# A change to a kernel

A Trainium2 kernel in raw Bass. Each change is traced through the code before it is run; then its result is given, and at the end why.

## The inputs

From the reference program:

~~~python
D_MODEL = 1024
BATCH = 1
SEQ = 256
DEPTH = 1
HEAD_DIM = 64
N_HEADS_A = 8
N_KV_A = 2
GQA_GROUP = N_HEADS_A // N_KV_A
N_HEADS_B = 8
WIDTH_A = N_HEADS_A * HEAD_DIM
WIDTH_B = N_HEADS_B * HEAD_DIM
KV_WIDTH_A = N_KV_A * HEAD_DIM
IN_WIDTH = WIDTH_A + 2 * KV_WIDTH_A + 3 * WIDTH_B
D_FF = 2816
CONV_WIDTH = 3
GRID_W = 64
ROPE_THETA = 10000.0
ROPE_AXIS_DIM = HEAD_DIM // 2
Q_BLOCK = 128
DIL_BLOCK = 64
DILATED_PATTERNS = ((128, 1), (512, 4), (2048, 16))
NORM_EPS = 1e-6
NEG_INF = -1e30
DEPTH_2 = 2
CTX_LEN = 256
ATT_HEADS = 8
ATT_HEAD_DIM = 64
ATT_QK_DIM = ATT_HEADS * 2 * ATT_HEAD_DIM
ATT_V_DIM = ATT_HEADS * 2 * ATT_HEAD_DIM
ROPE_BASE = 10000.0
ROPE_PAIRS = ATT_HEAD_DIM // 4
SSD_D_INNER = 2 * D_MODEL
SSD_HEAD_DIM = 64
SSD_HEADS = SSD_D_INNER // SSD_HEAD_DIM
SSD_GROUPS = 8
SSD_STATE = 128
SSD_CONV = 5
SSD_CHUNK = 128
SSD_CONV_DIM = SSD_D_INNER + 2 * SSD_GROUPS * SSD_STATE
D_FF_2 = 4 * D_MODEL
N_BRANCH = 2
N_MOD = 6
_drawn_inputs = setup_inputs
def setup_inputs(seed=0):
    out = dict(first_inputs(seed))
    for name, value in second_inputs(seed + 1).items():
        if name != "x":
            out[name + "_2"] = value
    return out
def setup_inputs(seed=0):
    import zlib
    import numpy as np
    out = dict(_drawn_inputs(seed))
    spreads = {}
    factors = {'conv_b': 4.52,
     'norm_mix_g_2': 4.553,
     'conv_b_2': 8.0,
     'ssd_d_2': 8.0,
     'ssd_norm_g_2': 7.683,
     'lambda_q1_2': 4.79,
     'lambda_k1_2': 8.0,
     'lambda_q2_2': 8.0,
     'lambda_k2_2': 8.0,
     'attn_subln_g_2': 8.0}
    for name, (base, spread) in spreads.items():
        noise = np.random.default_rng([zlib.crc32(name.encode()), seed]).standard_normal(out[name].shape)
        drawn = base * np.exp(spread * noise) if base else spread * noise
        out[name] = __import__('jax').numpy.asarray(drawn.astype(out[name].dtype))
    for name, factor in factors.items():
        out[name] = (out[name] * factor).astype(out[name].dtype)
    return out
~~~

## The kernel

This version passes the check below. Parts that the changes do not touch are left out, as marked.

~~~python
from contextlib import ExitStack, contextmanager
import numpy as np
import concourse.bass as bass
from concourse import mybir
F32 = mybir.dt.float32
F32R = mybir.dt.float32r
ALU = mybir.AluOpType
ACT = mybir.ActivationFunctionType
AX = mybir.AxisListType
P = 128
SEQ = 256
T = 2 * SEQ
D = 1024
KT = D // P
LT = SEQ // P
# ... lines 16 to 24 left out
GROUPS = 8
# ... lines 26 to 30 left out
YT = SSD_IN // P
N_MOD = 48
SLOTS = 4
SLAB = 2048
C_Z, C_X, C_B, C_C, C_DT, C_GA, C_GS = 3072, 5120, 7168, 8192, 9216, 9280, 10304
def shape_constants():
# ... lines 37 to 49 left out
    col = np.tile(np.arange(64, dtype=np.float32), 4)
# ... lines 51 to 70 left out
    def skip(self, sem, k=1):
        self.n[sem.name] = self.n.get(sem.name, 0) + k
# ... lines 73 to 77 left out
    def made(self, sem, k=1):
        self.skip(sem, k)
        return sem, k
    def need(self, sem, k=1):
        self.skip(sem, k)
        return sem, self.value(sem)
# ... lines 84 to 97 left out
def two_blocks(nc, a, const, out):
    with ExitStack() as ctx:
        def sb(name, shape):
            return ctx.enter_context(nc.sbuf_tensor(name, shape, F32))
        def sem(name):
            return ctx.enter_context(nc.semaphore(name))
# ... lines 104 to 106 left out
        AT, n_work = {}, 0
        with ExitStack() as plain:
            def work(name, *shape):
# ... lines 110 to 112 left out
                return plain.enter_context(nc.sbuf_tensor(name, [P, *shape], F32))
            xT = work("xT", KT, T)
            hT = work("hT", KT, T)
            ring = work("ring", SLOTS, SLAB)
            big1 = work("big1", 8192)
            big2 = work("big2", 8192)
            mid_v = work("mid_v", 4096)
            mid_o = work("mid_o", 4096)
            mid_a = work("mid_a", 4096)
        R = ctx.enter_context(nc.sbuf_tensor("rounded", [P, n_work], F32R))
        def view(buf, at, *dims):
            n = int(np.prod(dims))
            flat = buf[:, at:at + n]
            if len(dims) == 1:
                return flat
            if len(dims) == 2:
                return flat.rearrange("p (a b) -> p a b", a=dims[0])
            return flat.rearrange("p (a b c) -> p a b c", a=dims[0], b=dims[1])
# ... lines 131 to 164 left out
        def col(name, j=0):
            return V[:, rows[name] + j:rows[name] + j + 1]
# ... lines 167 to 206 left out
        tile_ready = sem("tile_ready")
        act_freed = sem("act_freed")
        dve_freed = sem("dve_freed")
        turned = sem("turned")
        turned_freed = sem("turned_freed")
# ... lines 212 to 215 left out
        squares, mean_sq, rms_ready, scaled = map(sem, ("squares", "mean_sq", "rms_ready", "scaled"))
# ... lines 217 to 235 left out
        split_ready = sem("split_ready")
        round_ready = sem("round_ready")
        hi_ready = sem("hi_ready")
        lo_ready = sem("lo_ready")
# ... lines 240 to 247 left out
        slab_loaded, slab_freed, slab_used, first_slab, up_slabs = [], [], [], {}, []
# ... lines 249 to 268 left out
        raw1 = view(big1, 0, 14, SEQ)
        sq1 = view(big2, 18 * SEQ, 14, SEQ)
        v1 = view(mid_v, 0, LT, 640)
        rot1 = view(big1, 14 * SEQ, 3, 2 * SEQ)
        o1 = view(mid_o, 0, LT, D)
        mix1 = view(mid_a, 0, KT, SEQ)
        cv1 = view(big2, 0, 2, 2, SEQ)
        qT = [view(big1, 0, KT, T), view(big1, 0, KT, SEQ)]
        kT = view(big1, KT * T, KT, T)
        v2 = view(mid_v, 0, TT, D)
# ... lines 279 to 281 left out
        prob = view(big2, 0, 2, 2 * T)
        amat = view(big2, 4 * T, 2, T)
        amatT = view(big2, 6 * T, 2, T)
        atmp = view(big2, 8 * T, 2, T)
        yg = [view(big2, 0, YT, T), view(big2, 0, YT, SEQ)]
        merged = [view(mid_a, 0, KT, T), view(mid_a, 0, KT, SEQ)]
        gs = xT
        x_back = [view(big2, KT * T, KT, T), view(big2, KT * T, KT, SEQ)]
        y_diag = view(K, 9 * P, TT, P)
        def slabs_at(*names):
            return [AT[name] + n * SLAB for name in names for n in range(2)]
        mix_at = [slabs_at("big2"), [AT["mid_a"] + SLAB, AT["big1"] + SLAB] + slabs_at("big2")]
        first_q = [slabs_at("mid_v"), [AT["mid_a"] + SLAB, AT["mid_a"]]]
        gate_at = [slabs_at("big2"), [AT["big1"] + 2 * SLAB, AT["mid_v"]] + slabs_at("big2")]
# ... lines 296 to 301 stand in the diff
        att_hi, att_lo = by_layer("big1", KT), by_layer("big1", KT, KT * T)
        EARLY_Y = [5, 8]
        def places(*spans):
            return [AT[name] + at for name, first, end, step in spans for at in range(first, end, step)]
        y_hi_at = [places(("big1", 1536, 2560, T), ("big1", 6656, 8192, T), ("big1", 0, 1536, T), ("big1", 2560, 6656, T)),
                   places(("big1", 1536, 2560, SEQ), ("big1", 6656, 7680, SEQ), ("big1", 0, 1536, SEQ), ("big1", 2560, 3072, SEQ))]
        y_lo_at = [places(("mid_a", 0, 2048, T), ("mid_v", 3072, 3584, T), ("mid_a", 2048, 4096, T), ("mid_v", 0, 3072, T),
                          ("mid_v", 3584, 4096, T)),
                   places(("mid_a", 2048, 4096, SEQ), ("mid_a", 0, 2048, SEQ))]
        def y_hi(l, f):
            return view(R, y_hi_at[l][f], T if l == 0 else SEQ)
        def y_lo(l, f):
            return view(R, y_lo_at[l][f], T if l == 0 else SEQ)
        hs_hi, hs_lo = view(R, AT["mid_o"], KT, T), view(R, AT["hT"], KT, T)
        def half_hi(s):
            return AT["ring"] + s * SLAB + SLAB // 2
        def group_hi(s, q):
            return half_hi(s) if q < 2 else AT["xT"] + (q - 2) * SLAB
        back = [view(mid_o, 0, KT, T), view(mid_o, 0, KT, SEQ)]
        merged_hi, merged_lo = by_layer("hT", KT), by_layer("mid_o", KT)
        hm_hi = [view(R, AT["mid_v"], KT, T), view(R, AT["mid_v"], KT, SEQ)]
        hm_lo = view(R, AT["hT"], KT, T)
        ffn_hi, ffn_lo = view(R, AT["big1"], FFT, SEQ), view(R, AT["big2"] + 8 * SEQ, FFT, SEQ)
        up_at = slabs_at("mid_o") + [AT["mid_a"]]
        up_rest_at = [AT["mid_a"] + SLAB, AT["mid_v"] + SLAB, AT["big1"] + 3 * SLAB]
        down_at = [AT["mid_o"] + SLAB, AT["mid_a"], AT["mid_a"] + SLAB, AT["mid_o"]]
        last_gate = nc.dram_tensor("last_gate", (KT, P), F32, kind="Internal").ap()
        last_x, res = view(mid_v, SLAB, LT, D), view(mid_v, 0, LT, D)
# ... lines 330 to 374 left out
        def _(sp):
            c = Counts(sp)
            done = slab_freed
            loaded = [0] * SLOTS
            total = [0]
            def booked(freed_at, n=1, used_at=None):
                s = len(done) % SLOTS
                loaded[s] += 16 * n
                slab_loaded.append((slot_loaded[s], loaded[s]))
                done.append(freed_at)
                slab_used.append(used_at or freed_at)
# ... lines 386 to 389 left out
            def freed(slab):
                if slab >= SLOTS:
                    sp.wait_ge(*done[slab - SLOTS])
# ... lines 393 to 408 left out
            def slabs(n, kt, width, src, tiles_done, body=SLOTS, parts=None):
                parts = parts or (lambda s, j: [(slot(s, kt, width), src(j))])
# ... lines 411 to 414 left out
                if turns >= 3:
                    slope = tiles_done(2 * body) - tiles_done(body)
                    s0 = len(done) - body
                    with sp.Fori(1, turns) as i:
                        for q in range(body):
                            s = (s0 + q) % SLOTS
                            sp.wait_ge(tile_ready, i * slope + (total[0] + tiles_done(body + q - SLOTS + 1) - slope))
                            for dst, part in parts(s, i * body + q):
                                sp.dma_start(dst, part).then_inc(slot_loaded[s], 16)
                    for j in range(body, body * turns):
                        booked((tile_ready, total[0] + tiles_done(j + 1)), len(parts(0, 0)))
                    for j in range(body * turns, n):
                        load(lambda s: parts(s, j), tiles_done(j + 1))
                total[0] += tiles_done(n)
# ... lines 429 to 436 left out
                    sp.dma_start(vstage[r % P:r % P + 1, r // P, e * HD:(e + 1) * HD],
                                 a[name].rearrange("(a b) -> a b", a=1)).then_inc(vec_loaded, 16)
            sp.dma_start(xin[:, LT:TT, :], a["ctx_2"][0].rearrange("(t p) d -> p t d", p=P)).then_inc(ctx_loaded, 16)
            slabs(1, KT, 256, None, lambda j: 2 * j, parts=lambda s, j: [
                (slot(s, KT, 256)[:, :, n * HD:(n + 1) * HD], w_in[:, :, 512 + HD * (n // 2):576 + HD * (n // 2)])
# ... lines 442 to 449 stand in the diff
                s = len(done) % SLOTS
                freed(len(done))
# ... lines 452 to 458 stand in the diff
            for n in range(KT):
                slabs(2, halves, P, lambda j: w_down[:, halves * j:halves * (j + 1), n * P:(n + 1) * P],
                      lambda j: (j + 1) // 2)
            for l in range(LAYERS):
                wi = of_layer("w_in_2", l)
                first_slab["q", l] = len(done)
# ... lines 465 to 470 left out
                first_slab["attn_o", l] = len(done)
# ... lines 472 to 474 left out
                after = [1, 2, 4, per_group]
# ... lines 476 to 484 left out
                s0 = len(done)
# ... lines 486 to 488 left out
                with sp.Fori(1, GROUPS) as g:
                    for q in range(4):
                        s = (s0 + q) % SLOTS
                        sp.wait_ge(tile_ready, g * per_group + (total[0] + after[q] - per_group))
# ... lines 493 to 538 left out
        def _(pe):
            c = Counts(pe)
            slab, tile, bank4, fences = [0], [0], [0], [0]
# ... lines 542 to 570 left out
            def mod_rows_of(n):
                w = slot(weights(), 2, D).rearrange("p k (t g q) -> p k t g q", g=4, q=32)
                done, kk = divmod(n, 4)
                if kk == 0 and done > 1:
                    pe.wait_ge(mod_copied, done - 1)
# ... lines 576 to 581 left out
            splits = [0]
            def split_weights(hi_at, lo_at, kt, width, k, place=None):
                s, n = slab[0] % SLOTS, splits[0]
                hi_at = hi_at if place is None else [place]
# ... lines 586 to 588 left out
                pe.wait_ge(*c.need(split_ready))
                return part_of_slab(hi_at, n, kt, width), part_of_slab(lo_at, n, kt, width) if lo_at else lo_slab(s, kt, width)
            def to_features(n, rhs, cols, freed, kt=KT, width=256, halves=1, loads=1, body=None,
                            rest=None, hi_at=None, lo_at=None, after=None, row_ready=None, first_at=(None, None), aside=4, first_rows=None,
                            begin=True, end=True, held=None, last_rows=None):
# ... lines 594 to 596 left out
                body = body or SLOTS * halves
                def work(j, i):
# ... lines 599 to 604 left out
                    for m in range(per_slab):
# ... lines 606 to 620 left out
                        if half == halves - 1:
                            mm.then_inc(*c.made(tile_ready))
# ... lines 623 to 625 left out
                def side_by_side():
# ... lines 627 to 630 left out
                    parts = []
                    for k in range(kt):
                        row_ready()
                        for m, b in enumerate(banks):
# ... lines 635 to 640 left out
                            if k == kt - 1:
                                mm.then_inc(*c.made(tile_ready))
# ... lines 643 to 657 left out
            def to_tokens(n, width, n_tok, freed, parts=None, hi_at=None, after=None):
                def work(j, i):
                    if parts:
                        w_hi, w_lo = split_weights(hi_at, None, KT, width, 16)
                        passes = [(parts[0], w_hi), (parts[0], w_lo), (parts[1], w_hi)]
                    else:
                        passes = [(hT, slot(weights(), KT, width))]
                    for t in range(n_tok):
                        b = tile[0] % 4
                        ring_wait(freed)
                        for k in range(KT):
                            for n_pass, (x, w) in enumerate(passes):
                                mm = pe.matmul(PS[:, b, 0:width], x[:, k, t * P:(t + 1) * P], w[:, k, :],
                                               start=(k == 0 and n_pass == 0),
                                               stop=(k == KT - 1 and n_pass == len(passes) - 1))
                        mm.then_inc(*c.made(tile_ready))
                        tile[0] += 1
                        if after:
                            after(j * n_tok + t)
                bodies(n, SLOTS, work, [(tile_ready, SLOTS * n_tok), (freed, SLOTS * n_tok)]
                       + [(q, 16) for q in slot_loaded] + [(split_ready, SLOTS)] * (parts is not None))
# ... lines 679 to 713 left out
            def one_behind(sq, cols, halves=1, first=1):
                def after(n):
                    k, half = divmod(n, halves)
                    if k >= first and half == halves - 1:
                        for done in range(0 if k == first else k - 1, k):
                            mean_square(done, sq, cols)
                return after
            def rows(n=1):
                return lambda: pe.wait_ge(*c.need(lo_ready, n))
            def turn_begin():
                c.skip(turned_freed, -4)
            def turn_end():
                pe.wait_ge(*c.need(turned_freed, 4))
            def turn(parts):
                b = 4 + bank4[0] % 4
                bank4[0] += 1
                ring_wait(turned_freed)
# ... lines 731 to 749 left out
            lat = lambda k: hT[:, k, 0:SEQ]
# ... lines 751 to 756 left out
            to_features(2, lat, SEQ, act_freed, first_rows=lambda: pe.wait_ge(*c.need(scaled)), end=False)
# ... lines 758 to 762 left out
            n_left = [min(P, n_rows - n * P) for n in range(n_stage)]
            for b in range(V_TURNS):
                turn([vstage[0:n_left[n], n, :] for n in range(4 * b, min(4 * b + 4, n_stage))])
            to_features(1, lat, SEQ, act_freed, loads=4, begin=False, end=False)
            to_tokens(1, 128, LT, act_freed)
            turn_end()
# ... lines 769 to 785 stand in the diff
                kind, hp, q = UNITS1[u]
                if u == UNITS1.index(("B", 0, 0)):
                    pe.wait_ge(*c.need(head_normed, 8))
                if u >= 2:
                    pe.wait_ge(*c.need(p_ready))
                for e in range(2):
# ... lines 792 to 837 left out
            bank4[0] = 0
            turn_begin()
            for f in range(KT):
                if f == 3:
                    pe.wait_ge(*c.need(o_done))
                if f == KT // 2:
# ... lines 844 to 852 stand in the diff
                        rest=lambda k: hm_lo[:, k, 0:SEQ], hi_at=up_at, lo_at=up_rest_at, end=False)
            splits[0] = 0
            def last_chunks(k):
                if k >= FFT - 2:
                    sem, freed_first = c.sofar(dve_freed)
                    pe.wait_ge(sem, freed_first + 1 + 2 * (k - (FFT - 2)))
            to_features(2 * KT, lambda k: ffn_hi[:, k, :], SEQ, dve_freed, kt=FFT // 2, width=P, halves=2, body=2 * KT,
                        rest=lambda k: ffn_lo[:, k, :], hi_at=down_at, after=one_behind(hT, T, 2),
                        begin=False, last_rows=last_chunks)
            for l in range(LAYERS):
                if l == 0:
                    mean_square(KT - 1, hT, T, (1, 1, 7))
                else:
                    mean_of_sums(hT, (3, 1, 7))
                c.skip(scaled, 2 * KT)
                n_half = 2 if l == 0 else 1
                q_cols = n_half * SEQ
                in_parts = dict(rest=lambda k: h_lo[:, k, 0:q_cols], hi_at=mix_at[l])
                hi = lambda k: h_hi[:, k, 0:q_cols]
                to_features(4, hi, q_cols, act_freed, row_ready=rows(), first_at=first_q[l], end=False, **in_parts)
                to_features(4, lambda k: h_hi[:, k, :], T, act_freed, rest=lambda k: h_lo[:, k, :], hi_at=mix_at[l],
                            begin=False, end=False)
# ... lines 875 to 943 left out
                to_features(4, lambda k: att_hi[l][:, k, :], q_cols, dve_freed, rest=lambda k: att_lo[l][:, k, :],
                            hi_at=mix_at[l], after=decay_sums, begin=False)
# ... lines 946 to 953 left out
                def product(n, parts=range(2), begins=False):
# ... lines 955 to 957 left out
                    if parts[0] == 0:
                        if n not in (3, 5):
                            c.skip(slot_loaded[s], 32 if q == 2 else 16)
                            pe.wait_ge(*c.need(split_ready))
# ... lines 962 to 965 left out
                        elif n in gate_before and not begins:
                            pe.wait_ge(*c.need(dve_freed))
                    width = P if q < 2 else 256
                    w_hi, w_lo = view(R, group_hi(s, q), KT, width), lo_slab(s, KT, width)
                    if n < 4:
                        m, cols = (P, q_cols) if n == 3 else (0, T)
                        for k in range(KT):
                            if begins and n == 0:
                                pe.wait_ge(*c.need(lo_ready))
# ... lines 975 to 987 left out
                    if n < 4 or parts[-1] == 1:
                        mm.then_inc(*c.made(tile_ready))
# ... lines 990 to 1068 left out
                def skip_gate(j, rows=range(KT)):
                    s, b = (s0 + j) % SLOTS, gate_bank(l, j)
                    if rows[0] == 0:
                        c.skip(slot_loaded[s], 16)
                        pe.wait_ge(*c.need(split_ready))
                        if j >= 3:
                            pe.wait_ge(*c.need(act_freed))
                        elif j == 0:
                            wait_silu(4 - l)
                        elif l == 0 or j == 2:
                            pe.wait_ge(*c.need(dve_freed))
# ... lines 1080 to 1084 left out
                    if rows[-1] == KT - 1:
                        mm.then_inc(*c.made(tile_ready))
# ... lines 1087 to 1115 left out
                pe.wait_ge(*c.need(act_freed, 3))
                to_features(KT, lambda k: y_hi(l, k), q_cols, dve_freed, kt=YT, width=P,
                            rest=lambda k: y_lo(l, k), hi_at=gate_at[l], body=KT, end=False, last_rows=lambda k: pe.wait_ge(*c.need(lo_ready)))
                c.skip(gated, KT)
                to_features(4, lambda k: merged_hi[l][:, k, :], q_cols, dve_freed, rest=lambda k: merged_lo[l][:, k, :],
                            hi_at=gate_at[l], row_ready=rows(), aside=2, begin=False, after=one_behind(out_sq[l], q_cols, first=2) if l else None)
# ... lines 1122 to 1130 left out
                def last_hidden(n):
                    def wait(k):
                        if k == 0 or k >= n - 3:
                            pe.wait_ge(*c.need(lo_ready))
                    return wait
                if l == 0:
                    for half in range(2):
                        begun = first_row if half == 0 else dict(held=dve_freed, body=HIDT // 4)
                        to_features(HIDT // 4, h_of, T, lo_ready, end=False, **h_parts, **begun)
                        to_features(KT, hid_of, T, dve_freed, kt=YT, width=P, body=KT, end=half == 1,
                                    last_rows=last_hidden(YT), **hid_parts)
                else:
# ... lines 1143 to 1148 left out
                    for n in range(2):
                        for kk in range(OUT_SLABS):
                            w_hi, w_lo = split_weights(mlp_at[l], None, OUT_KT, 512, 16)
                            for t in range(LT):
                                if n == 0 and kk == 0:
                                    pe.wait_ge(*c.need(lo_ready))
                                elif n == 0 and kk == OUT_SLABS - 1 and t == 0:
                                    pe.wait_ge(*c.need(lo_ready, 2))
# ... lines 1157 to 1163 left out
                                if kk == OUT_SLABS - 1:
                                    mm.then_inc(*c.made(tile_ready))
# ... lines 1166 to 1169 left out
        def _(act):
            c = Counts(act)
            tile, bank4, fences = [0], [2], [0]
# ... lines 1173 to 1181 left out
            def square_of_tile(k, sq, cols):
                act.wait_ge(*c.need(dve_freed))
# ... lines 1184 to 1186 left out
            def round_first(slabs, n, at):
                act.wait_ge(*slab_loaded[slabs[n]])
                act.activation(view(R, at[n], SLAB), ring[:, slabs[n] % SLOTS, :], ACT.Copy).then_inc(*c.made(round_ready))
            def unload(dst, cols, func=ACT.Copy, scale=1.0):
                b = tile[0] % 4
                tile[0] += 1
                act.wait_ge(*c.need(tile_ready))
                act.activation(dst, PS[:, b:b + 1, 0:cols], func, scale=scale).then_inc(*c.made(act_freed))
# ... lines 1195 to 1198 left out
            def round_part(n, at, slab, size=SLAB):
                act.activation(view(R, at[n % len(at)], size), ring[:, slab % SLOTS, 0:size], ACT.Copy)\
                    .then_inc(*c.made(round_ready))
            def round_slab(slabs, n, at, size=SLAB):
                if n >= len(slabs):
                    return
                act.wait_ge(*slab_loaded[slabs[n]])
                if n >= len(at):
                    act.wait_ge(*slab_used[slabs[n - len(at)]])
                round_part(n, at, slabs[n], size)
            def passed(n):
                c.skip(tile_ready, n)
                tile[0] += n
            def turned_to(dst, n, gain=None, freed=turned_freed):
                b = 4 + bank4[0] % 4
                bank4[0] += 1
                act.wait_ge(*c.need(turned))
                if gain is None:
                    act.activation(dst, PS[:, b, 0:n], ACT.Copy).then_inc(*c.made(freed))
                else:
                    act.activation(dst, PS[:, b, 0:n], ACT.Copy, scale=gain).then_inc(*c.made(freed))
            act.wait_ge(*c.need(vec_ready))
            act.activation(spare[:, 0:1], eps[:, 0:1], ACT.Sqrt)
            for t in range(LT):
                act.wait_ge(x_loaded[t], 16)
                act.activation(x_squares[:, t, :], xin[:, t, :], ACT.Square, accum_out=x_sums[:, t:t + 1])\
                    .then_inc(*c.made(act_step))
            act.wait_ge(*c.sofar(act_step))
# ... lines 1227 to 1233 stand in the diff
                act.wait_ge(small_loaded, 16 * 9 * LAYERS)
                act.activation(neg_a[:, :, :], head_in[:, :, 64:128], ACT.Exp).then_inc(*c.made(lam_exp))
                act.wait_ge(turned_freed, SETUP_TURNS)
                for e, name in enumerate(("c_2", "c_ctx_2")):
                    act.activation(craw[:, :, e], V[:, rows[name]:rows[name] + KT], ACT.Copy).then_inc(*c.made(act_step))
                act.wait_ge(*c.sofar(act_step))
                act.activation(ctan[:, :, :], craw[:, :, :], ACT.Tanh, scale=0.5).then_inc(*c.made(cond_tanh))
            def unload_head(j):
                b = tile[0] % 4
                tile[0] += 1
                act.wait_ge(*c.need(tile_ready))
                act.activation(sq1[:, j, :], PS[:, b, 0:SEQ], ACT.Square).then_inc(*c.made(head_sq))
                act.activation(raw1[:, j, :], PS[:, b, 0:SEQ], ACT.Copy).then_inc(*c.made(act_freed))
            def head_roots(n):
# ... lines 1248 to 1253 stand in the diff
            for j in range(4, 6):
# ... lines 1255 to 1264 stand in the diff
            for n in range(4, 7):
                head_roots(n)
            for t in range(LT):
                unload(v1[:, t:t + 1, P + 256:P + 512], 256)
            def exp1(u):
# ... lines 1270 to 1278 left out
            def weightsT(u, n):
# ... lines 1280 to 1282 left out
                act.activation(amatT[:, u % 2, 0:n], PS[:, 6, 0:n], ACT.Copy).then_inc(*c.made(at_ready))
            def squares_of_half(t, e):
                act.activation(view(big1, 5120, 512), o1[:, t, e * 512:(e + 1) * 512], ACT.Square,
# ... lines 1286 to 1302 left out
            c.skip(a_ready, 2)
            c.skip(o_ready, 2)
            for t in range(LT):
                act.wait_ge(o_done, n_u - LT + 1 + t)
                squares_of_half(t, 1)
            c.skip(o_done, n_u)
# ... lines 1309 to 1330 stand in the diff
                    b = (tile0 + 2 * j + e) % 4
                    act.wait_ge(*c.need(tile_ready))
                    act.activation(cv1[:, j % 2, e, :], PS[:, b, 0:SEQ], ACT.Identity, scale=col("conv_w", 44 + 22 * e + j),
                                   bias=col("conv_b", 22 * e + j)).then_inc(*c.made(conv_mid))
                round_slab(ups, 3 + j, up_at)
                if j >= FFT - 2:
                    round_slab(downs, j - (FFT - 2), down_at, down_words)
# ... lines 1338 to 1344 left out
            c.skip(dve_freed, 2 * FFT)
            for n in range(2, len(downs)):
                round_slab(downs, n, down_at, down_words)
                if n >= 5 and n % 2:
                    square_of_tile((n - 5) // 2, hT, T)
            passed(KT)
            for l in range(LAYERS):
# ... lines 1352 to 1354 left out
                s0 = first_slab["q", l]
                a0 = first_slab["attn_o", l]
# ... lines 1357 to 1371 left out
                for k in range(KT):
                    halves_of = [slice(e * SEQ, (e + 1) * SEQ) for e in range(2)]
                    act.wait_ge(*c.need(scaled, 2))
# ... lines 1375 to 1378 left out
                    ins.then_inc(*c.made(hi_ready))
# ... lines 1380 to 1445 left out
                def round_of_group(g, q):
# ... lines 1447 to 1449 left out
                    act.activation(view(R, group_hi(s, q), words), ring[:, s, 0:words], ACT.Copy).then_inc(*c.made(round_ready))
# ... lines 1451 to 1454 left out
                for k in range(KT // 2):
                    act.activation(hs_hi[:, k, :], hT[:, k, :], ACT.Copy).then_inc(*c.made(hi_ready))
                act.wait_ge(*c.need(dt_one))
                act.activation(dtx[4][:, :, :], dtx[3][:, :, :], ACT.Ln).then_inc(*c.made(dt_ln))
                for k in range(KT // 2, KT):
                    act.activation(hs_hi[:, k, :], hT[:, k, :], ACT.Copy).then_inc(*c.made(hi_ready))
# ... lines 1461 to 1465 left out
                for t in range(TT):
# ... lines 1467 to 1473 left out
                    if t == 0:
                        act.wait_ge(*c.need(dve_freed, KT // 2))
# ... lines 1476 to 1480 left out
                act.wait_ge(*c.need(dve_freed, KT // 2))
# ... lines 1482 to 1490 left out
                def middle(g, p, j):
                    act.wait_ge(*c.need(tile_ready))
# ... lines 1493 to 1500 left out
                def gate_of_z(p, b):
                    act.wait_ge(*c.need(tile_ready))
# ... lines 1503 to 1545 left out
                def round_of_gate(j):
                    s = (g0 + j) % SLOTS
                    act.wait_ge(*slab_loaded[g0 + j])
                    act.activation(view(R, half_hi(s), SLAB // 2), ring[:, s, 0:SLAB // 2], ACT.Copy).then_inc(*c.made(round_ready))
                def skip_gate(j):
                    act.wait_ge(*c.need(tile_ready))
                    act.activation(gs[:, j, 0:q_cols], PS[:, gate_bank(l, j), 0:q_cols], ACT.Tanh, scale=0.5).then_inc(*c.made(act_freed))
                def turn_of(g, p, last=None, first=False):
                    after = g + 1 < GROUPS
# ... lines 1555 to 1601 left out
                def gained(tiles):
                    for f in tiles:
                        act.activation(y_hi(l, f), yg[l][:, f, :], ACT.Copy, scale=col("ssd_norm_g_2", l * YT + f))\
                            .then_inc(*c.made(hi_ready))
# ... lines 1606 to 1658 left out
                def rests_done(n):
                    act.wait_ge(lo_ready, rests_before + n)
# ... lines 1661 to 1696 left out
                for k in range(KT):
                    act.wait_ge(*c.need(gated))
                    act.activation(merged_hi[l][:, k, :], back[l][:, k, :], ACT.Copy).then_inc(*c.made(hi_ready))
# ... lines 1700 to 1712 left out
                for k in range(KT):
                    act.wait_ge(*c.need(scaled, halves))
                    for e in range(halves):
                        r = slice(e * SEQ, (e + 1) * SEQ)
                        act.activation(hm_hi[l][:, k, r], PS[:, 5 + k % 3, r], ACT.Identity, bias=mod[:, 24 + k, e:e + 1])\
                            .then_inc(*c.made(hi_ready))
# ... lines 1719 to 1721 left out
                def square(n):
# ... lines 1723 to 1727 left out
                    act.activation(hid_hi[l][:, n:n + 1, :], PS[:, b:b + 1, 0:q_cols], ACT.Copy).then_inc(*c.made(hi_ready))
# ... lines 1729 to 1757 left out
            for t in range(LT):
# ... lines 1759 to 1767 left out
                act.activation(res[:, t, 0:512], res[:, t, 0:512], ACT.Copy, scale=s_inv[:, t:t + 1]).then_inc(*c.made(out_ready))
# ... lines 1769 to 1771 left out
        def _(dve):
# ... lines 1773 to 1778 left out
            def settle(sem=None):
                dve.wait_ge(*c.sofar(sem or dve_step))
# ... lines 1781 to 1786 left out
            def norm(gain, cols, rest=None):
# ... lines 1788 to 1797 left out
                for k in range(KT):
                    if rest and k >= 3:
                        dve.wait_ge(*taken[k - 3])
                    for e in range(-(-cols // SEQ)):
                        r = slice(e * SEQ, (e + 1) * SEQ)
                        dst = PS[:, 5 + k % 3, r] if rest else hT[:, k, r]
                        dve.scalar_tensor_tensor(out=dst, in0=xT[:, k, r], scalar=gain(k, e), in1=rstd[:, r],
                                                 op0=ALU.mult, op1=ALU.mult).then_inc(*c.made(scaled))
# ... lines 1806 to 1813 left out
            def next_tile():
                b = tile[0] % 4
                tile[0] += 1
                dve.wait_ge(*c.need(tile_ready))
# ... lines 1818 to 1830 left out
            bank4 = [2 + KT]
            def rest_of_turned(lo, hi, gain, n):
                b = 4 + bank4[0] % 4
                bank4[0] += 1
                dve.wait_ge(*c.need(hi_ready))
                dve.scalar_tensor_tensor(out=lo, in0=PS[:, b, 0:n], scalar=gain, in1=hi, op0=ALU.mult, op1=ALU.subtract)\
                    .then_inc(*c.made(turned_freed))
            def rest_of(lo, x, hi):
                dve.wait_ge(*c.need(hi_ready))
                dve.tensor_tensor(lo, x, hi, ALU.subtract).then_inc(*c.made(lo_ready))
            def copy_mods(n):
                done, kk = divmod(n, 4)
                dve.wait_ge(*c.need(mod_ready))
                if kk == 3:
                    m0 = 8 * (done % (N_MOD // 8))
                    turned_rows = mod_rows[:, done % 2, :]
                    dve.transpose(turned_rows, PS[:, 4 + done % 2, 0:256]).then_inc(*c.made(mod_copied))
# ... lines 1848 to 1861 left out
            def from_turn(dst, n, parts=1):
# ... lines 1863 to 1866 left out
                dve.tensor_copy(dst, src.rearrange("p (a b) -> p a b", a=parts) if parts > 1 else src)\
                    .then_inc(*c.made(turned_freed))
# ... lines 1869 to 1871 left out
            settle(turned_freed)
            dve.wait_ge(const_loaded, 16)
            dve.wait_ge(*c.need(rms_ready))
            step(dve.reciprocal(x_rstd, x_rms))
            settle()
            for t in range(LT):
                dve.tensor_scalar(x_diag[:, t, :], ident, x_rstd[:, t:t + 1], None, ALU.mult).then_inc(*c.made(rms_diag))
            dve.wait_ge(*c.need(rms_spread))
# ... lines 1880 to 1885 stand in the diff
                    pr = view(big1, 14 * SEQ + (2 * l + n) * HD, HD)
                    step(dve.tensor_tensor(pr, lam_in[:, l, 2 * n, :], lam_in[:, l, 2 * n + 1, :], ALU.mult))
                    settle()
                    ins = dve.reduce_sum(lam_s[:, 2 * l + n:2 * l + n + 1], pr, AX.X)
                    if l == LAYERS - 1 and n == 1:
# ... lines 1891 to 2009 left out
                    settle(a_ready)
                if u in (3, 5):
                    norm_head(12 + (u - 3) // 2)
                if u - 2 in mods_of[0]:
                    copy_mods(mods_of[0][u - 2])
# ... lines 2015 to 2020 stand in the diff
            norm(lambda k, e: col("norm2_g", k), SEQ,
                 lambda k: rest_of(hm_lo[:, k, 0:SEQ], PS[:, 5 + k % 3, 0:SEQ], hm_hi[1][:, k, :]))
            tile0 = tile[0]
            for j in range(FFT):
                for e in range(2):
                    b = (tile0 + 2 * j + e) % 4
                    dve.wait_ge(*c.need(conv_mid))
                    c.skip(tile_ready)
                    cv = cv1[:, j % 2, e, :]
                    step(dve.scalar_tensor_tensor(out=cv[:, 1:SEQ], in0=PS[:, b, 0:SEQ - 1], scalar=col("conv_w", 22 * e + j),
                                                  in1=cv[:, 1:SEQ], op0=ALU.mult, op1=ALU.add))
                    settle()
                    dve.scalar_tensor_tensor(out=cv[:, 0:SEQ - 1], in0=PS[:, b, 1:SEQ], scalar=col("conv_w", 88 + 22 * e + j),
# ... lines 2034 to 2039 left out
                dve.tensor_tensor(PS[:, bv, 0:SEQ], PS[:, bg, 0:SEQ], cv1[:, j % 2, 1, :], ALU.mult).then_inc(*c.made(dve_freed))
                settle()
                settle(dve_freed)
                dve.tensor_tensor(ffn_lo[:, n, :], PS[:, bv:bv + 1, 0:SEQ], ffn_hi[:, n, :], ALU.subtract)\
                    .then_inc(*c.made(dve_freed))
# ... lines 2045 to 2051 left out
            for k in range(KT):
                b = next_tile()
                dve.tensor_tensor(xT[:, k, 0:SEQ], xT[:, k, 0:SEQ], PS[:, b, 0:SEQ], ALU.add).then_inc(*c.made(dve_freed))
            for l in range(LAYERS):
# ... lines 2056 to 2058 left out
                def rest_of_mix(k):
                    dve.wait_ge(*c.need(hi_ready))
# ... lines 2061 to 2064 left out
                    ins.then_inc(*c.made(lo_ready))
# ... lines 2066 to 2127 left out
                for t in range(TT):
                    b = next_tile()
                    dve.tensor_tensor(dtx[0][:, t, :], PS[:, b, 0:64], head_in[:, l, 0:64], ALU.add).then_inc(*c.made(dve_freed))
# ... lines 2131 to 2153 left out
                dve.wait_ge(act_freed, act_total(l, 1))
                def merge(n):
                    b = next_tile()
                    h = merged[l][:, n:n + 1, :]
                    dve.scalar_tensor_tensor(out=h, in0=h, scalar=1.0, in1=PS[:, b:b + 1, 0:q_cols], op0=ALU.add,
                                             op1=ALU.mult).then_inc(*c.made(dve_freed))
# ... lines 2160 to 2202 left out
                def gate_of_z(p, b):
# ... lines 2204 to 2206 left out
                    dve.scalar_tensor_tensor(out=h, in0=h, scalar=1.0, in1=PS[:, (4 + b) % 3, :], op0=ALU.add, op1=ALU.mult)\
                        .then_inc(*c.made(dve_freed))
# ... lines 2209 to 2248 left out
                def rest_of_y(tiles):
                    for f in tiles:
                        if f == YT - 2:
                            dve.wait_ge(*c.need(sq_added, 2 * GROUPS - 1))
                        dve.wait_ge(*c.need(hi_ready))
                        dve.scalar_tensor_tensor(out=y_lo(l, f), in0=yg[l][:, f, :], scalar=col("ssd_norm_g_2", l * YT + f),
                                                 in1=y_hi(l, f), op0=ALU.mult, op1=ALU.subtract).then_inc(*c.made(lo_ready))
# ... lines 2256 to 2297 left out
                dve.wait_ge(act_freed, act_total(l, 2))
# ... lines 2299 to 2305 left out
                for k in range(KT):
# ... lines 2307 to 2309 left out
                    dve.tensor_tensor(g, g, PS[:, b, 0:q_cols], ALU.mult).then_inc(*c.made(dve_freed))
# ... lines 2311 to 2315 left out
                def add_gated(gate_of, src=xT, sq=None):
                    for k in range(KT):
                        b = next_tile()
                        for e in range(halves):
# ... lines 2320 to 2322 left out
                            if e == halves - 1:
                                ins.then_inc(*c.made(dve_freed))
# ... lines 2325 to 2327 left out
                def rest_of_mlp(k):
                    dve.wait_ge(*c.need(hi_ready, halves))
                    for e in range(halves):
                        r = slice(e * SEQ, (e + 1) * SEQ)
                        dve.scalar_tensor_tensor(out=hm_lo[:, k, r], in0=PS[:, 5 + k % 3, r], scalar=mod[:, 24 + k, e:e + 1],
                                                 in1=hm_hi[l][:, k, r], op0=ALU.add, op1=ALU.subtract)\
                            .then_inc(*c.made(lo_ready))
# ... lines 2335 to 2340 left out
                def rest_of_hidden(n, b):
                    dve.wait_ge(*c.need(hi_ready))
                    dve.tensor_tensor(hid_lo[l][:, n, :], PS[:, b, 0:q_cols], hid_hi[l][:, n, :], ALU.subtract)\
                        .then_inc(*c.made(lo_ready))
# ... lines 2345 to 2386 left out
        def _(pool):
# ... lines 2388 to 2406 left out
            def rest_in_place(s, hi_at, lo_at, size):
# ... lines 2408 to 2410 left out
                ins.then_inc(*c.made(split_ready))
            def rests(slabs, at, body=SLOTS, size=SLAB, lo_at=None):
                with c.loop(len(slabs) // body, [(round_ready, body), (split_ready, body)]):
                    for q in range(body):
                        s = slabs[q] % SLOTS
                        pool.wait_ge(*c.need(round_ready))
                        lo = lo_at[q] if lo_at else AT["ring"] + s * SLAB
                        rest_in_place(s, at[q % len(at)], lo, size)
            def split(slabs, hi_at):
                def one(q, i, slope, free_slope):
# ... lines 2421 to 2426 left out
                    raw, hi = ring[:, s, :], view(R, hi_at[n % 2], SLAB)
                    for r in in_pieces(SLAB):
# ... lines 2429 to 2431 left out
                    rest_in_place(s, hi_at[n % 2], AT["ring"] + s * SLAB, SLAB)
                    split_slabs.append(slabs[q])
                body, turns = min(4, len(slabs)), len(slabs) // 4
                for q in range(body):
                    one(q, 0, 0, 0)
                if turns >= 2:
                    moved = [(slab_loaded[slabs[q + body]][1] - slab_loaded[slabs[q]][1],
                              slab_used[slabs[q + body]][1] - slab_used[slabs[q]][1]) for q in range(body)]
                    with c.loop(turns - 1, [(pool_step, body), (split_ready, body)]) as i:
                        for q in range(body):
                            one(body + q, i, *moved[q])
                    split_slabs.extend(slabs[2 * body:])
            def first_rests(slabs, at):
# ... lines 2445 to 2450 stand in the diff
            for l in range(LAYERS):
                ny = len(y_chunks(l))
                q_cols = ny * P
                if l == 0:
                    s0 = first_slab["q", l]
# ... lines 2456 to 2461 left out
                    a0 = first_slab["attn_o", l]
                    split(range(a0, a0 + 4), mix_at[l])
                else:
                    s0 = first_slab["q", l]
                    first_rests(range(s0, s0 + 4), first_q[l] + mix_at[l][2:4])
                    rests(range(s0 + 4, s0 + 16), mix_at[l])
                    a0 = first_slab["attn_o", l]
                    rests(range(a0, a0 + 4), mix_at[l])
                s0 = first_slab["ssd", l]
                def rest_of_group(q):
                    s, words = (s0 + q) % SLOTS, SLAB // 2 if q < 2 else SLAB
                    pool.wait_ge(*c.need(round_ready))
                    rest_in_place(s, group_hi(s, q), AT["ring"] + s * SLAB, words)
# ... lines 2475 to 2494 left out
                def group(g, p):
                    nxt, after = g + 1 < GROUPS, g + 2 < GROUPS
# ... lines 2497 to 2606 left out
~~~

## The check

Each version is built for the chip and then run in the instruction-level simulator with its race detector on. The run must end, and the outputs must be finite and agree with the reference within bounds. A version can fail by a data race, a semaphore race, a deadlock, NaN or inf, wrong values, a read of memory that it has not written, or a refusal by the build. The simulator fills memory that was never written with NaN and refuses most reads of bytes that still belong to an earlier tile.

## Change 1, to the kernel above

~~~diff
--- before.py
+++ after.py
@@ -296,6 +296,9 @@
         mlp_at = [slabs_at("mid_o"), slabs_at("mid_a") + [AT["mid_o"] + SLAB, AT["mid_o"]]]
         first_mlp = [[AT["big1"] + 2 * SLAB, AT["big1"] + 3 * SLAB], mlp_at[1][0:2]]
         out_sq = [view(big1, 0, KT, T), view(mid_v, SLAB, KT, SEQ)]
+        lat_hi, lat_lo = view(R, AT["big2"], KT, SEQ), view(R, AT["big2"] + SLAB, KT, SEQ)
+        mix_hi, mix_lo = view(R, AT["mid_a"], KT, SEQ), view(R, AT["big2"], KT, SEQ)
+        in_at, out_at = slabs_at("mid_a"), [AT["mid_v"] + SLAB, AT["big1"] + 3 * SLAB]
         h_hi, h_lo = view(R, AT["mid_o"], KT, T), view(R, AT["big2"] + KT * T, KT, T)
         def by_layer(name, tiles_n, at=0):
             return [view(R, AT[name] + at, tiles_n, T), view(R, AT[name] + at, tiles_n, SEQ)]
@@ -442,8 +445,10 @@
                 for n in range(4)])
             slabs(1, KT, 128, lambda j: w_in[:, :, 640:768], lambda j: 2 * j)
             sp.dma_start(K[:, 3 * P:], const[:, 3 * P:]).then_inc(tables_loaded, 16)
+            first_slab["in"] = len(done)
             wide(w_in, 768, 6)
             load_mods(len(mods_of[0]))
+            first_slab["out"] = len(done)
             wide(w_out, 0, 4)
             for j in range(FFT):
                 up_slabs.append(len(done))
@@ -452,7 +457,7 @@
                 for e in range(2):
                     c0 = j * P + e * D_FF
                     sp.dma_start(slot(s, KT, 256)[:, :, e * P:(e + 1) * P], w_up[:, :, c0:c0 + P]).then_inc(slot_loaded[s], 16)
-                booked((split_ready, j + 1), 2, (tile_ready, total[0] + 2 * (j + 1)))
+                booked((split_ready, 10 + j + 1), 2, (tile_ready, total[0] + 2 * (j + 1)))
             total[0] += 2 * FFT
             halves = FFT // 2
             first_slab["down"] = len(done)
@@ -769,17 +774,20 @@
             bank4[0] = 2
             for n in range(3):
                 head_squares(n)
-            to_features(4, lat, SEQ, act_freed, begin=False, end=False)
+            in_parts = dict(rest=lambda k: lat_lo[:, k, :], hi_at=in_at)
+            pe.wait_ge(*c.need(lo_ready, KT))
+            to_features(4, lambda k: lat_hi[:, k, :], SEQ, act_freed, begin=False, end=False, **in_parts)
             head_squares(3)
             pe.wait_ge(tables_loaded, 16)
             pe.wait_ge(*c.need(head_normed, 6))
             for n in range(3):
                 pe.matmul(PS[:, 4 + n, :], turn1, raw1[:, 2 * n:2 * n + 2, :], start=True, stop=True).then_inc(*c.made(rot_ready))
-            to_tokens(1, 256, LT, act_freed)
+            to_tokens(1, 256, LT, act_freed, parts=(lat_hi, lat_lo), hi_at=in_at)
             pe.wait_ge(*c.need(rot_done, 3))
             for n in range(4, 7):
                 head_squares(n)
-            to_tokens(1, 256, LT, act_freed)
+            to_tokens(1, 256, LT, act_freed, parts=(lat_hi, lat_lo), hi_at=in_at)
+            splits[0] = 0
             ring_end(act_freed)
             c.skip(head_rms, 4)
             def scores1(u):
@@ -844,9 +852,12 @@
                     pe.wait_ge(*c.need(tok_scaled, LT))
                 turn([o1[:, t, f * P:(f + 1) * P] for t in range(LT)])
             bank4[0] = 2 + KT
-            c.skip(turned_freed, -4)
-            to_features(4, lambda k: mix1[:, k, :], SEQ, dve_freed, after=one_behind(hT, SEQ),
-                        first_rows=lambda: pe.wait_ge(*c.need(turned_freed)))
+            def later_mix(k):
+                if k >= KT - 4:
+                    pe.wait_ge(*c.need(turned_freed))
+            to_features(4, lambda k: mix_hi[:, k, :], SEQ, dve_freed, after=one_behind(hT, SEQ), rest=lambda k: mix_lo[:, k, :],
+                        hi_at=out_at, last_rows=later_mix)
+            splits[0] = 0
             mean_square(KT - 1, hT, SEQ, (1, 1, 3))
             c.skip(scaled, KT)
             to_features(FFT, lambda k: hm_hi[1][:, k, :], SEQ, dve_freed, loads=2, body=FFT, row_ready=rows(), aside=2,
@@ -1227,7 +1238,6 @@
             act.activation(x_rms, x_sums, ACT.Sqrt, scale=1.0 / D, bias=eps[:, 0:1]).then_inc(*c.made(rms_ready))
             c.skip(turned, SETUP_TURNS)
             c.skip(turned_freed, SETUP_TURNS)
-            c.skip(scaled, KT)
             def conditions():
                 act.wait_ge(*c.need(lam_sum))
                 act.activation(lam_s[:, 4:8], lam_s[:, 0:4], ACT.Exp).then_inc(*c.made(lam_exp))
@@ -1248,6 +1258,10 @@
                 act.wait_ge(*c.need(head_ms))
                 act.activation(sq1[:, 2 * n:2 * n + 2, :], PS[:, 4 + n % 4, :].rearrange("p (a b) -> p a b", a=2), ACT.Sqrt,
                                scale=1.0 / HD, bias=eps[:, 0:1]).then_inc(*c.made(head_rms))
+            ins_of = range(first_slab["in"], first_slab["in"] + 6)
+            for k in range(KT):
+                act.wait_ge(*c.need(scaled))
+                act.activation(lat_hi[:, k, :], hT[:, k, 0:SEQ], ACT.Copy).then_inc(*c.made(hi_ready))
             for j in range(4):
                 unload_head(j)
             conditions()
@@ -1255,10 +1269,14 @@
                 unload_head(j)
             for t in range(LT):
                 unload(v1[:, t:t + 1, 0:P], P)
+            for n in range(2):
+                round_slab(ins_of, n, in_at)
             for n in range(3):
                 head_roots(n)
             for j in range(6, 14):
                 unload_head(j)
+                if j in (7, 9, 11, 13):
+                    round_slab(ins_of, (j - 3) // 2, in_at)
             head_roots(3)
             for t in range(LT):
                 unload(v1[:, t:t + 1, P:P + 256], 256)
@@ -1309,22 +1327,27 @@
             roots_of_half(1)
             c.skip(tok_scaled, 2 * LT)
             bank4[0] = 0
+            outs = range(first_slab["out"], first_slab["out"] + 4)
+            for n in range(2):
+                round_slab(outs, n, out_at)
             for f in range(KT):
-                turned_to(mix1[:, f, :], SEQ, col("outa_norm_g", f) if f < 4 else col("outb_norm_g", f - 4))
+                turned_to(mix_hi[:, f, :], SEQ, col("outa_norm_g", f) if f < 4 else col("outb_norm_g", f - 4), hi_ready)
             bank4[0] = 2 + KT
             passed(KT)
             ups = up_slabs
             downs = range(first_slab["down"], first_slab["down"] + 2 * KT)
             for k in range(KT):
                 square_of_tile(k, hT, SEQ)
-                if k in (3, 5):
-                    round_slab(ups, k // 2 - 1, up_at)
+                if k in (1, 3):
+                    round_slab(outs, 2 + k // 2, out_at)
+                if k in (4, 5):
+                    round_slab(ups, k - 4, up_at)
             root(SEQ)
             for k in range(KT):
                 act.wait_ge(*c.need(scaled))
                 act.activation(hm_hi[1][:, k, :], PS[:, 5 + k % 3, 0:SEQ], ACT.Copy).then_inc(*c.made(hi_ready))
             round_slab(ups, 2, up_at)
-            c.skip(lo_ready, KT)
+            c.skip(lo_ready, 2 * KT)
             tile0 = tile[0]
             def taps(j):
                 for e in range(2):
@@ -1880,6 +1903,9 @@
             for k in range(KT):
                 dve.scalar_tensor_tensor(out=hT[:, k, 0:SEQ], in0=xT[:, k, 0:SEQ], scalar=x_gain[:, k:k + 1],
                                          in1=PS[:, 4, 0:SEQ], op0=ALU.mult, op1=ALU.mult).then_inc(*c.made(scaled))
+            settle(scaled)
+            for k in range(KT):
+                rest_of(lat_lo[:, k, :], hT[:, k, 0:SEQ], lat_hi[:, k, :])
             dve.wait_ge(small_loaded, 16 * 9 * LAYERS)
             for l in range(LAYERS):
                 for n in range(2):
@@ -2015,6 +2041,10 @@
             settle(mod_read)
             c.skip(t_ready, 2)
             scale_half(1)
+            bank4[0] = 0
+            for f in range(KT):
+                rest_of_turned(mix_lo[:, f, :], mix_hi[:, f, :], col("outa_norm_g", f) if f < 4 else col("outb_norm_g", f - 4), SEQ)
+            bank4[0] = 2 + KT
             for k in range(KT):
                 b = next_tile()
                 dve.tensor_tensor(xT[:, k, 0:SEQ], xT[:, k, 0:SEQ], PS[:, b, 0:SEQ], ALU.add).then_inc(*c.made(dve_freed))
@@ -2445,6 +2475,8 @@
                 for n, hi_at in enumerate(at):
                     pool.wait_ge(*c.need(round_ready))
                     rest_in_place(slabs[n] % SLOTS, hi_at, AT["ring"] + slabs[n] % SLOTS * SLAB, SLAB)
+            rests(range(first_slab["in"], first_slab["in"] + 6), in_at, body=6)
+            rests(range(first_slab["out"], first_slab["out"] + 4), out_at)
             rests(up_slabs, up_at, body=FFT, lo_at=(FFT // 2) * up_rest_at)
             rests(range(first_slab["down"], first_slab["down"] + 2 * KT), down_at, size=FFT // 2 * P)
             c.skip(o_done, len(UNITS1))
~~~

### Trace

1. Hunks in order.
 - Views: lat_hi = big2[0:2048], lat_lo = big2[2048:4096], mix_hi = mid_a[0:2048], mix_lo = big2[0:2048]. in_at = mid_a 0 and 2048; out_at = mid_v+2048 and big1+6144.
 - sync: first_slab["in"] and ["out"]; the up slabs are booked on split_ready 10+j+1.
 - PE, in-projection: the last four feature slabs and two token slabs take parts, after a wait for lo_ready 8.
 - PE, out-projection: mix_hi/mix_lo, out_at, last_rows=later_mix; the -4 skip of turned_freed goes.
 - act: the skip of scaled goes; eight lat_hi copies; rounding of six "in" slabs and four "out" slabs; turned_to writes mix_hi and increments hi_ready; up roundings move to k=4,5; the lo_ready skip becomes 16.
 - dve: settle(scaled), eight rest_of, eight rest_of_turned.
 - pool: two new rests calls ahead of the ups.

2. Footprints in the first block. sq1 is big2 4608..8192, clear of lat_hi and lat_lo. prob (0..2048), amat (2048..3072) and amatT (3072..4096) do overlap them. Can a softmax write land while PE still reads lat_hi? exp1 follows a score product, which PE issues after the last to_tokens, and the Trainium skill's TensorE page says MATMULs start and complete in program order. amat and amatT come later still. Closed. The homes of xin, vstage and x_squares are in left-out lines, so overlap with setup staging cannot be tested.

3. lat_hi and lat_lo. DVE makes scaled eight times, and `settle(scaled)` covers its own read-back of hT. Act's `act.wait_ge(*c.need(scaled))` runs 1..8 in place of the removed skip, so its later counts stay right. `rest_of` waits hi_ready 1..8 and raises lo_ready to 8. PE waits `c.need(lo_ready, KT)` = 8, and DVE reached each rest only after its hi copy. Both operands start at partition 0 and the output is a view of R, a legal subtract. Does DVE wait on act while act waits on DVE? Act's eight copies need only scaled, already issued; conditions() needs lam_sum, which DVE makes after the rests. No cycle.

4. "in" slabs. Four slabs precede them (two features, one K, one V), so in[0..3] take slots 0..3 again and in[4], in[5] reuse slots 0 and 1. Act rounds 0 and 1 after heads 4,5 and the first V tiles. At j=7 it rounds index 2, waiting slab_used[in 0], the tiles of heads 6 and 7, which act has just unloaded. j=9 gives 3, j=11 gives 4 (after heads 10,11), j=13 gives 5 (after 12,13). PE needs split 3 for heads 10,11, split 5 for the first token slab and split 6 for the second. Each rounding precedes the act step that would otherwise wait for PE, so there is no circular wait. hi_at uses n%2 with n = 0..5 on both sides.

5. Pool. `rests(..., body=6)` makes one turn, waiting round_ready 1..6 and giving split_ready 1..6 with the rest in place in the ring. The next call, body 4, gives 7..10. Ups then give 11 onward. Does sync agree? `10 + j + 1` for j=0 is 11. "in" and "out" slots stay booked on tile_ready, right because PE reads the low part from the ring itself. Other absolute uses of split_ready, if any, are out of sight.

6. Turned outputs. Banks: act sets bank4 = 0, DVE sets bank4 = 0 and PE sets bank4 = 0, so f uses 4..7 twice on all three. Act copies a bank, then hi_ready, then DVE reads it, then turned_freed. Act and DVE never read a bank together. Both use the same gain expression, and hi_ready needs continue at 9..16.

7. turned_freed in PE. Let the count be B. turn_begin gives B-4; eight turns bring it to B+4, the last four waiting B+1..B+4. later_mix at k = 4,5,6,7 waits B+5..B+8. Rows 0..3 are covered by the turns themselves, both hi and lo, because the increment rides on the DVE write of lo. The old code subtracted 4 and waited eight times, also ending at B+8. The call sites of last_rows are left out, but last_chunks and last_hidden use it per row k together with rest. Banks 4..7 are free by row 7, before any mean_square reuses one.

8. Cycle check there. DVE reaches rest_of_turned after scale_half(1); PE fills four banks before needing any free, and its f=4 wait on tok_scaled is met by scale_half(1). Act finishes roots_of_half(1) first, then waits for out[0] and out[1] to load. Those follow modulation slabs that PE consumes during the units. No loop appears.

9. "out" slabs 2 and 3. At k=1 act has dve_freed for tiles 0,1, so slab 0 is spent; round_slab(outs, 2) waits the same tiles. At k=3, slab 1 is spent. PE needs slab 2 at tile 4 and slab 3 at tile 6. Before them, after(3) needs squares up to tile 2 and after(5) up to tile 4; act's square for tile 4 comes after its k=3 rounding. No deadlock.

10. Do up slabs trample the out weights? Up 0: hi at mid_o 0 (o1, already transposed), rest at mid_a+2048, away from mix_hi; rounded at k=4. Up 1: rest to mid_v+2048, which is out_at[0], holding slab 2 until tile 5. Its rounding follows `square_of_tile(5)`, which waits for DVE's use of tile 5, and pool waits for that rounding. With the former k=3,5 pattern the answer for up 1 would be the same. Up 2: hi at mid_a 0 (mix_hi) and rest at big1+6144 (out_at[1]), rounded only after act has taken all scaled of the second norm, which needs all eight tiles. Closed.

11. Remaining footprints. out_at: v1 ends at mid_v 1280, rot1 at big1 5120, and the squares scratch covers big1 5120..5632; both slabs sit above. hm_hi[1] is mid_v 0..2048. mix_lo over prob is written after o_done has let the final transposes run. cv1 overwrites mix_lo only after conv_mid, later than all out tiles. in_at and mix_hi share mid_a, but the turned copies come after every in-projection matmul.

12. Later counts. lo_ready: PE 8 then rows 9..16; act skips `2 * KT`; DVE makes 16. hi_ready reaches 16 on act and DVE before the norm rests. splits is reset to 0 after both stages (6 and 4, both even). tile_ready and act_freed totals do not change, so act_total holds. turned_freed still totals eight for this stage, only from DVE.

13. Weighing. The riskiest access is up 1's rest into mid_v+2048 over the out weights; the waits in `square_of_tile(5)` close it. Every printed count agrees, and the schedule adds no cycle. What remains is setup staging that cannot be seen. The forecast is a pass.

Verdict before the run: it passes the check (chance of passing: 77 in 100).

### Result

The version passed the check. It also gave the right result on a Trainium2 chip.

## Why change 1 passed

A near version failed with a data race:

~~~text
RaceCondition: Single-core race (core 0)
WRITE(ring) without proper synchronization with prior op READ(ring) which is Pool instruction #64, but this WRITE is only synchronized with Pool instructions through #63. The current op is SDMA packets on HWDGE queue of SP (qSPDynamicHW) engines 0,1,2,3,4,5,6,7,8,9,10,11,12,13,14,15 (#70 on engine 0).
Prior Instruction I-21884 :  PL TensorTensor wait:S[round_ready]>=11 out=[dt.float32r@rounded_set+43008:[[45056, 128], [1, 512]]] in=[dt.float32@ring_set+4096:[[8192, 128], [1, 512]], dt.float32r@rounded_set+36864:[[45056, 128], [1, 512]]] op=AluOpType.subtract 
[cut]
~~~

From that version to this one:

~~~diff
--- before.py
+++ after.py
@@ -458,5 +458,5 @@
                     c0 = j * P + e * D_FF
                     sp.dma_start(slot(s, KT, 256)[:, :, e * P:(e + 1) * P], w_up[:, :, c0:c0 + P]).then_inc(slot_loaded[s], 16)
-                booked((split_ready, j + 1), 2, (tile_ready, total[0] + 2 * (j + 1)))
+                booked((split_ready, 10 + j + 1), 2, (tile_ready, total[0] + 2 * (j + 1)))
             total[0] += 2 * FFT
             halves = FFT // 2
~~~

The place most likely to break is the reuse of ring slots by the up slabs. `freed` makes SP wait on `done[slab - SLOTS]`, so up slab 4 reloads the slot of up slab 0 on the booking of j = 0. Pool now raises split_ready six times for "in" and four for "out" first, so up 0 finishes at 11, and `booked((split_ready, 10 + j + 1), ...)` asks for exactly that.

The near version has `j + 1`: a wait for 1, met by the first "in" slab. Its message fits. Pool #64 waits round_ready 11, the eleventh rounding. It reads ring+4096 (slot 2) and rounded+36864 (`mid_o`, `up_at[0]`) and writes rounded+43008 (`mid_a` + 2048, `up_rest_at[0]`): the first piece of up 0. The SP write is likely up 4's load; the message does not name it. Order through #63 likely comes from up 3's wait for the tiles of the last "out" slab.

Before the change `j + 1` was right in the code, because the up slabs were Pool's first. The rule, that a wait on a cumulative count must include increments added ahead of it, comes from the code; the message confirms the missing order. The near version on a chip: not run.

The trace in hindsight. The forecast was right. Step 5 decided it: "`10 + j + 1` for j=0 is 11", six plus four plus one. It did not say that this booking guards the reload of up 0's slot by up 4; step 13 ranked the write into mid_v+2048 as riskier.

Step 11 is false in "cv1 overwrites mix_lo only after conv_mid": the act write of `cv1` itself raises conv_mid, and what precedes it is `act.wait_ge(*c.need(tile_ready))` on the up tiles.

The per-row calls of `last_rows` (step 7), the booking inside `wide` (steps 4 and 5), and the modulation slabs (step 8) rest on left-out lines. The simulator pass settles for its run the doubts on setup staging and on other uses of split_ready.

To carry over. When a change adds producers ahead of existing ones on a cumulative semaphore, recount every absolute wait on it, above all waits that free a ring slot for a DMA reload.
